# A change to a kernel

A Trainium2 kernel in Tile for eight cores. Each change is traced through the code before it is run; then its result is given, and at the end why.

## The inputs

From the reference program:

~~~python
D_MODEL = 1024
BATCH = 1
SEQ = 512
DEPTH = 2
D_MIX = D_MODEL
CHUNK = 128
A_GROUPS = 4
A_WIDTH = D_MIX // 4
A_HEAD = A_WIDTH // A_GROUPS
B_GROUPS = 4
B_WIDTH = D_MIX // 4
CONV_W = 3
C_HEADS = 4
C_WIDTH = D_MIX // 2
C_HEAD = C_WIDTH // C_HEADS
ROPE_BASE = 10000.0
D_PROJ = 2 * A_WIDTH + 3 * B_WIDTH + 4 * C_WIDTH
D_FF = 2816
MACARON = 0.5
EPS = 1e-6
kernel_name = "hybrid_gmlp_shortconv_retention_macaron"
_drawn_inputs = setup_float32
def setup_float32(seed: int = 0) -> dict:
    key = jax.random.key(0)
    ks = jax.random.split(key, 18)
    f32 = jnp.float32
    def w(k, shape, fan_in):
        return jax.random.normal(k, shape, f32) * (fan_in ** -0.5)
    def gain(k, shape):
        return 1.0 + 0.1 * jax.random.normal(k, shape, f32)
    return {
        "x": jax.random.normal(ks[0], (BATCH, SEQ, D_MODEL), f32),
        "ffn1_norm": gain(ks[1], (DEPTH, D_MODEL)),
        "ffn1_w_gate": w(ks[2], (DEPTH, D_MODEL, D_FF), D_MODEL),
        "ffn1_w_up": w(ks[3], (DEPTH, D_MODEL, D_FF), D_MODEL),
        "ffn1_w_down": w(ks[4], (DEPTH, D_FF, D_MODEL), D_FF),
        "mix_norm": gain(ks[5], (DEPTH, D_MODEL)),
        "w_in": w(ks[6], (DEPTH, D_MODEL, D_PROJ), D_MODEL),
        "gmlp_v_norm": gain(ks[7], (DEPTH, A_WIDTH)),
        "gmlp_w_s": w(ks[8], (DEPTH, A_GROUPS, CHUNK, CHUNK), CHUNK),
        "gmlp_b_s": 1.0 + 0.1 * jax.random.normal(ks[9], (DEPTH, A_GROUPS, CHUNK), f32),
        "conv_w": w(ks[10], (DEPTH, CONV_W, B_WIDTH), CONV_W),
        "ret_gn": gain(ks[11], (DEPTH, C_WIDTH)),
        "w_out": w(ks[12], (DEPTH, D_MIX, D_MODEL), D_MIX),
        "ffn2_norm": gain(ks[13], (DEPTH, D_MODEL)),
        "ffn2_w_gate": w(ks[14], (DEPTH, D_MODEL, D_FF), D_MODEL),
        "ffn2_w_up": w(ks[15], (DEPTH, D_MODEL, D_FF), D_MODEL),
        "ffn2_w_down": w(ks[16], (DEPTH, D_FF, D_MODEL), D_FF),
        "final_norm": gain(ks[17], (D_MODEL,)),
    }
def setup_float32(seed=0):
    import zlib
    import numpy as np
    out = dict(_drawn_inputs(seed))
    spreads = {}
    factors = {}
    for name, (base, spread) in spreads.items():
        noise = np.random.default_rng([zlib.crc32(name.encode()), seed]).standard_normal(out[name].shape)
        drawn = base * np.exp(spread * noise) if base else spread * noise
        out[name] = __import__('jax').numpy.asarray(drawn.astype(out[name].dtype))
    for name, factor in factors.items():
        out[name] = (out[name] * factor).astype(out[name].dtype)
    return out
def setup_inputs():
    return {k: jnp.asarray(v).astype(jnp.bfloat16) for k, v in setup_float32(0).items()}
~~~

## The kernel

This version passes the check below. Parts that the changes do not touch are left out, as marked.

~~~python
import contextlib
import math
import ml_dtypes
import numpy as np
import concourse.bass as bass
from concourse import mybir
BF = mybir.dt.bfloat16
F32 = mybir.dt.float32
ALU = mybir.AluOpType
ACT = mybir.ActivationFunctionType
SYNC = mybir.DependencyInfo(mybir.DependencyClass.Sync, mybir.DependencyReason.DATA)
NCORE = 8
S, D, FF = 512, 1024, 2816
FL = FF // NCORE
DEPTH = 2
NCH = 4
KT = D // 128
EPS = 1e-6
# ... lines 19 to 29 left out
def _consts():
    ident = np.eye(128, dtype=np.float64)
# ... lines 32 to 54 left out
    one = np.ones((128, 1))
    first = np.concatenate([ident, sel, 0.5 * sel, one], axis=1)
# ... lines 57 to 62 left out
def _const_f32():
# ... lines 64 to 66 left out
    neghalf = np.full((128, 1), -0.5)
# ... lines 68 to 101 left out
RAW = (0, 1, 2, 4, 5)
SPLIT = (0, 1, 2, 3)
# ... lines 104 to 111 left out
class Bank:
    def __init__(self, cls, shape, dtype):
        self.cls, self.shape, self.dtype = cls, shape, dtype
        self.left, self.t, self.idx, self.end, self.used = 0, None, None, 0.0, {}
# ... lines 116 to 118 left out
class Sched:
    def __init__(self):
        self.nodes = []
        self.ctx = ("init", 0)
    def add(self, eng, dur, deps, fn=None, banks=(), chain=True, tmin=0.0, stage=None, kind=None):
        n = Node()
        n.kind = kind or eng
        n.ctx = self.ctx
        n.eng, n.dur, n.fn, n.banks, n.chain, n.tmin, n.stage = eng, dur, fn, banks, chain, tmin, stage
        n.deps = [d for d in deps if d is not None]
        n.succ, n.end, n.start, n.idx = [], None, None, len(self.nodes)
        for d in n.deps:
            d.succ.append(n)
        for b in banks:
            b.left += 1
        self.nodes.append(n)
        return n
    def run(self, classes, alloc):
# ... lines 137 to 163 left out
        while left:
# ... lines 165 to 191 left out
            if pick is None:
# ... lines 193 to 196 left out
                for n in order:
                    if n.start is None and any(b.idx is not None for b in n.banks):
                        print("READY held", n.fn.__qualname__, n.stage, [(d.fn.__qualname__ if d.fn else None, d.start) for d in n.deps])
            assert pick is not None, "schedule deadlock"
            t, n = pick
            if n.eng == "PE" and self.fill_after.end is not None:
                f = max(free_t.get("PE", 0.0), self.fill_after.end + 1.0)
# ... lines 204 to 219 left out
            if n.fn is not None:
# ... lines 221 to 223 left out
                print("NODE", eng_map[n.eng], round(n.start, 3), round(n.end, 3), n.fn.__qualname__.split(">.")[-2][:-2] if False else n.fn.__qualname__.replace("kernel.<locals>.", ""), q0, q1, n.stage)
# ... lines 225 to 229 left out
                if not s.pending:
                    ready.setdefault(s.eng, []).append(s)
            left -= 1
        return max(n.end for n in order)
def kernel(tc, ins, outs):
    nc = tc.nc
# ... lines 236 to 242 stand in the diff
    ca_d = nc.inline_tensor(ca_np, name="const_a")
    cb_d = nc.inline_tensor(cb_np, name="const_b")
    cc_d = nc.inline_tensor(cc_np, name="const_core")
    with contextlib.ExitStack() as es:
        cst = es.enter_context(tc.sbuf_pool(name="cst", bufs=1))
        wts = es.enter_context(tc.sbuf_pool(name="wts", bufs=1))
        wff = es.enter_context(tc.sbuf_pool(name="wff", bufs=3))
        xch = es.enter_context(tc.sbuf_pool(name="xch", bufs=1))
        xrp = es.enter_context(tc.sbuf_pool(name="xrp", bufs=2))
        act = es.enter_context(tc.sbuf_pool(name="act", bufs=1))
        CLASSES = {"mm": 3, "dn": 2, "sm": 3}
# ... lines 254 to 258 left out
        es.enter_context(tc.manual_schedule(engines={EN.PE, EN.Activation, EN.DVE, EN.Pool, EN.SP}))
        sc = Sched()
        sc.rank = main_rank
        add = sc.add
        ca = cst.tile([128, ca_np.shape[1]], BF, name="ca")
        cb = cst.tile([128, cb_np.shape[1]], BF, name="cb")
        neghalf_t = cst.tile([128, 1], F32, name="neghalf")
        cc = cst.tile([128, 132], F32, name="cc")
        ident = ca[:, 0:128]
        sel1 = ca[:, 128:144]
        selh = ca[:, 144:160]
        ones_b = ca[:, 160:161]
        shift = [cb[:, 0:128], cb[:, 128:256], ident]
        halo = [cb[:, 256:384], cb[:, 384:512]]
        csn = cb[:, 512:1024].rearrange("p (c n f) -> p c n f", c=2, n=NCH)
        neghalf = neghalf_t[:]
        decay = cc[:, 0:128]
# ... lines 276 to 282 stand in the diff
        win = [wts.tile([128, KT, PW], BF, name=f"win{l}") for l in range(DEPTH)]
        wout = [wts.tile([128, D], BF, name=f"wout{l}") for l in range(DEPTH)]
        wsn = [cst.tile([128, 128], BF, name=f"wsn{l}") for l in range(DEPTH)]
        wsT = [cst.tile([128, 128], BF, name=f"wsT{l}") for l in range(DEPTH)]
        bsc = [cst.tile([128, 1], BF, name=f"bsc{l}") for l in range(DEPTH)]
        bsh = [cst.tile([128, 1], F32, name=f"bsh{l}") for l in range(DEPTH)]
        vgB = [cst.tile([128, 32], BF, name=f"vgB{l}") for l in range(DEPTH)]
        cwB = [cst.tile([128, 3, 32], BF, name=f"cwB{l}") for l in range(DEPTH)]
        gnc = [cst.tile([128, 1], BF, name=f"gnc{l}") for l in range(DEPTH)]
# ... lines 292 to 300 stand in the diff
            def fn():
                d = (nc.sync if eng == SP else nc.scalar).dma_start(out=o_() if callable(o_) else o_, in_=i_)
                if paced and last_mm[0] is not None:
                    tc.add_manual_dep(d.ins, last_mm[0].ins.name, SYNC, reason="pace")
            s = add(eng, 0.4 if eng == SP else 0.1, list(deps) + all_loads[-8:-7], fn, tmin=tmin)
            all_loads.append(add(DMA, kb / 331.0, [s], kind="LP" if paced else "LD"))
            return all_loads[-1]
        ld = {}
        W = {}
        def ffn_loads(l, f, after=None, tmin=0.0, gap=0.0, mid=None):
            key = (l, f)
            def get(i):
                def g():
                    if key not in W:
                        W[key] = (
                            wff.tile([128, KT, 2, FL], BF, name="wgu"),
                            wff.tile([128, 3, D], BF, name="wd"),
                        )
                    return W[key][i]
                return g
            paced = tmin > 0.0
            out = []
            t = [tmin]
            def one(o_, i_, kb):
                out.append(load(o_, i_, kb, after or (), t[0], paced))
                t[0] += gap
            step = 2 if paced else 4
            for k in range(0, KT, step):
                for i, nm in enumerate(("gate", "up")):
                    src = ins[f"{f}_w_{nm}"][l].rearrange("(k p) f -> p k f", p=128)
                    one((lambda i=i, k=k: get(0)()[:, k:k + step, i, :]), src[:, k:k + step, :], 90 * step)
            if mid:
                mid()
            src = ins[f"{f}_w_down"][l]
            one(lambda: get(1)()[:, 0, :], src[0:128, :], 262)
            one(lambda: get(1)()[:, 1, :], src[128:256, :], 262)
# ... lines 337 to 350 stand in the diff
        def mix_win_load(l, deps=(), tmin=0.0, paced=False):
            def get():
                if wraw[l] is None:
                    wraw[l] = wts.tile([128, 3328], BF, name="wraw")
                return wraw[l]
            out = []
            npc = 2
            w_ = 3328 // npc
            for j in range(npc):
                out.append(load((lambda j=j: get()[:, j * w_:(j + 1) * w_]),
                                ins["w_in"][l, :, j * w_:(j + 1) * w_], 852 / npc, deps, tmin + j * 1.5, paced))
            ld["win", l] = out
        def mix_small_loads(l, tmin=0.0, paced=False):
            out = []
            def one(o_, i_, kb):
                out.append(load(o_, i_, kb, (), tmin, paced))
            one(wsn[l][:], ins["gmlp_w_s"][l, bass.ds(hd, 1)].rearrange("o t s -> (o t) s"), 64)
            one(bsc[l][:], ins["gmlp_b_s"][l, bass.ds(hd, 1)].rearrange("o (t u) -> (o t) u", u=1), 16)
            one(vgB[l][:], ins["gmlp_v_norm"][l:l + 1, bass.ds(pid * 32, 32)].to_broadcast([128, 32]), 32)
            one(gnc[l][64:128, :], ins["ret_gn"][l, bass.ds(pid * 64, 64)].rearrange("(p u) -> p u", u=1), 16)
            one(cwB[l][:], ins["conv_w"][l:l + 1, :, bass.ds(pid * 32, 32)].to_broadcast([128, 3, 32]), 96)
            one(wout[l][0:32, :], ins["w_out"][l, bass.ds(pid * 32, 32), :], 64)
            one(wout[l][32:64, :], ins["w_out"][l, bass.ds(pid * 32 + 256, 32), :], 64)
            one(wout[l][64:128, :], ins["w_out"][l, bass.ds(pid * 64 + 512, 64), :], 128)
            ld["small", l] = out
        coll = [None]
        sem_i = [0]
        def exchange(out_ap, in_ap, **kw):
            s_ = coll[0].sems[sem_i[0]]
            sem_i[0] += 1
            inc = coll[0].remote_dma_broadcast_einops(out_ap, in_ap, remote_sem=s_, **kw)
            coll[0].wait_inc(s_, inc, acquire=[out_ap])
        def add_exchange(deps, fn, kb=262):
            tr = add(POOL, 0.12, deps, fn)
            return add(DMA, 0.73 * kb / 262, [tr])
        def mix_win_stage(l, eng):
            def parts():
# ... lines 388 to 414 left out
            for i, sz in enumerate(sizes):
                ne = nc.vector if eng == DVE else nc.gpsimd
                dur = 0.07 + sz / 3840.0 if eng == DVE else 0.06 + sz / 1000.0
                def fn(i=i, ne=ne):
                    o_, i_, _ = parts()[i]
                    ne.tensor_copy(o_, i_)
                done.append(add(eng, dur, ld["win", l], fn, chain=False))
            ld["winx", l] = [add_exchange(
                done, (lambda c=c: exchange(win[l][:, :, c:c + 320], wst[l][:, :, c:c + 320],
                                            rearrange="R p S c -> S p R c")), 655) for c in (0, 320)]
        def mix_small_prep(l):
            bk = Bank("sm", [128, 128], BF)
            tmp = cst.tile([128, 128], BF, name=f"wstmp{l}")
            a = add(PE, 0.1, [ld["small", l][0], ld["ca"]],
                    lambda: nc.tensor.transpose(bk.t[:], wsn[l][:], ident), [bk])
            b_ = add(ACTE, 0.16, [a], lambda: nc.scalar.mul(tmp[:], bk.t[:], 0.5), [bk])
            c = add(POOL, 0.3, [b_], lambda: nc.gpsimd.affine_select(
                out=wsT[l][:], in_=tmp[:], pattern=[[1, 128]], compare_op=ALU.is_ge,
                fill=0.0, base=0, channel_multiplier=-1))
            d = add(DVE, 0.07, [ld["small", l][1]],
                    lambda: nc.vector.tensor_scalar(bsh[l][:], bsc[l][:], 0.5, None, ALU.mult))
            e = add(DVE, 0.07, [ld["small", l][3]],
                    lambda: nc.vector.tensor_copy(gnf[l][64:128, :], gnc[l][64:128, :]))
            f = add(DVE, 0.4, [e, ld["small", l][7]], lambda: nc.vector.tensor_scalar(
                wout[l][64:128, :], wout[l][64:128, :], gnf[l][64:128, :], None, ALU.mult))
            ld["prep", l] = [c, d, f] + ld["small", l]
# ... lines 441 to 448 stand in the diff
            def tr():
                for i in range(i0, i1):
                    nc.tensor.transpose(bk.t[:, i - i0, :], g8[:, i, :], ident[0:8, 0:8])
            p_ = add(PE, 0.06 * (i1 - i0), deps + [ld["ca"]], tr, [bk])
            return add(DVE, 0.1, [p_], lambda: nc.vector.tensor_copy(gT[:, i0:i1, :], bk.t[:]), [bk])
        gain0_n = gains(0, 2, [ld["g0"]])
        gainf_n = add(DVE, 0.07, [gain0_n], lambda: nc.vector.tensor_copy(gTf[:], gT[:, 0, :]))
        xready = {}
# ... lines 457 to 463 stand in the diff
            sc.ctx = ("init", n)
            T = {}
            def sq():
                T["junk"] = act.tile([128, D], BF, name="junk", tag=f"ob{n}")
                T["ss"] = tile("ss", [128, 1], F32, n)
                nc.scalar.activation(T["junk"][:], xs[n][:], ACT.Square, accum_out=T["ss"][:])
            a = add(ACTE, 1.04, [ld["x", n]], sq)
            def ms():
                T["ms"] = tile("ms", [128, 1], F32, n)
                nc.vector.tensor_scalar(T["ms"][:], T["ss"][:], 1.0 / D, EPS, ALU.mult, ALU.add)
            b = add(DVE, 0.07, [a], ms)
            def rs():
                rs0[n] = tile("rs", [128, 1], F32, n)
                nc.gpsimd.tensor_tensor(rs0[n][:], T["ms"][:], neghalf, ALU.pow)
            c = add(POOL, 0.51, [b, nh_n], rs)
            rready[0, n] = [c]
            evs = []
            for q in range(4):
                bk = Bank("dn" if n == 0 and q >= 2 else "sm", [128, 2, 128], BF)
                def tr(q=q, bk=bk):
                    for k in range(2):
                        o = (2 * q + k) * 128
                        nc.tensor.transpose(bk.t[:, k, :], xs[n][:, o:o + 128], ident)
                e = add(PE, 0.2, [ld["x", n], ld["ca"]], tr, [bk])
                def ev(q=q, bk=bk):
                    if q < 3:
                        nc.vector.tensor_tensor(
                            xT0[n][:, 2 * q:2 * q + 2, :], bk.t[:],
                            gT[:, 0, 2 * q:2 * q + 2].unsqueeze(2).to_broadcast([128, 2, 128]), ALU.mult)
                    else:
                        for k in range(2):
                            nc.scalar.activation(xT0[n][:, 2 * q + k, :], bk.t[:, k, :], ACT.Copy,
# ... lines 496 to 514 stand in the diff
            last_mm[0] = nc.tensor.matmul(*a, **k)
        def ffn(b, n, l, f):
            T = {}
            stage = ("main", b, n)
            woven = (b, n) == (0, 0)
            bx = Bank("mm", [128, 2, 96], F32)
            bg = Bank("mm", [128, 2, 128], F32)
            bu = Bank("mm", [128, 2, 128], F32)
            first = list(xready[b, n])
            pcs = ld[l, f]["gu"]
            q_ = len(pcs) // 2
            def g_x(k0):
                def fn():
                    w = W[l, f][0]
                    for k in range(k0, k0 + 2):
                        mm(bx.t[:], xT_k(b, n, k), w[:, k, :, 256:352], start=(k == 0), stop=(k == KT - 1))
                return fn
            def g_w(bk, wi, j, k0):
                def fn():
                    w = W[l, f][0]
                    for k in range(k0, k0 + 4):
                        mm(bk.t[:, j, :], w[:, k, wi, j * 128:(j + 1) * 128], xT_k(b, n, k),
                           start=(k == 0 and (j == 0 or not woven)), stop=(k == KT - 1 and (j == 1 or not woven)))
                return fn
            def wblock(bk, wi, prev):
                for j in range(2):
                    for k0 in (0, 4):
                        prev = [add(PE, 0.268, prev + pcs[0:(k0 // 4 + 1) * q_], g_w(bk, wi, j, k0), [bk],
                                    chain=False, stage=stage)]
                return prev
            def xblock(prev):
                for k0 in range(0, KT, 2):
                    prev = [add(PE, 0.2, prev + pcs[0:(k0 // 4 + 1) * q_], g_x(k0), [bx], chain=False, stage=stage)]
                return prev
            if woven:
                halves = {}
                p_ = first
                for h_ in range(2):
# ... lines 553 to 555 left out
                    for wi, bk_ in ((0, bg), (1, bu)):
                        for j in range(2):
                            p_ = [add(PE, 0.268, p_ + pcs[0:(h_ + 1) * q_], g_w(bk_, wi, j, 4 * h_), [bk_],
                                      chain=False, stage=stage)]
# ... lines 560 to 584 left out
            else:
# ... lines 586 to 595 left out
                rB = add(ACTE, 0.16, [rbm], f_rB, [bR])
                def f_gs():
                    T["gs"] = tile("gs", [128, 2, 128], F32, n)
                    nc.vector.tensor_tensor(T["gs"][:], bg.t[:], T["rB"][:].unsqueeze(1).to_broadcast([128, 2, 128]),
                                            ALU.mult)
                gs = add(DVE, 0.335, pg + [rB], f_gs, [bg])
                sg = add(ACTE, 0.31, [gs], silu)
            pu = pu0 if woven else wblock(bu, 1, pg)
            hh = add(DVE, 0.335, pu + [sg], lambda: nc.vector.tensor_tensor(
                get_h()[:, 0:2, :], T["sg"][:], bu.t[:], ALU.mult), [bu])
# ... lines 606 to 608 left out
            d = ld[l, f]["d"]
            partial_out(b, n, (2, 0, 1), lhs, {2: [h2, d[2]], 0: [hh, d[0]], 1: [hh, d[1]]}, False,
                        (lambda: rs_ap(b, n)) if b in RAW else None, rready.get((b, n), []))
        def partial_out(b, n, ks, lhs, kdeps, whole, scale=None, sdeps=()):
# ... lines 613 to 615 left out
            for j in range(2):
                bk = Bank("dn", [128, 512], F32)
                prev = []
                for i, kk in enumerate(ks):
                    def fn(j=j, i=i, kk=kk, bk=bk):
                        a, w = lhs(kk)
                        mm(bk.t[:], a, w[:, j * 512:(j + 1) * 512], start=(i == 0), stop=(i == len(ks) - 1))
                    prev = [add(PE, 0.265, prev + kdeps[kk], fn, [bk])]
                def cp(o, w, e, j=j, bk=bk):
                    def fn():
                        if "ob" not in T:
                            T["ob"] = act.tile([128, D], BF, name=f"ob{n}", tag=f"ob{n}")
                        dst, src = T["ob"][:, j * 512 + o:j * 512 + o + w], bk.t[:, o:o + w]
                        if scale is None:
                            nc.vector.tensor_copy(dst, src) if e == DVE else nc.scalar.copy(dst, src)
                        elif e == DVE:
                            nc.vector.tensor_scalar(dst, src, scale(), None, ALU.mult)
                        else:
# ... lines 634 to 640 stand in the diff
                    xs_.append(add_exchange(cps, lambda j=j: exchange(
                        recv[n][:, j * 512:(j + 1) * 512], T["ob"][:, j * 512:(j + 1) * 512],
                        rearrange="R (S a) f -> S (R a) f"), 131))
                    cps = []
            if not xs_:
                xs_.append(add_exchange(cps, lambda: exchange(recv[n][:], T["ob"][:], rearrange="R (S a) f -> S (R a) f")))
            reduce_norm(b, n, xs_)
        carry = {}
        def mixer(b, n, l):
            T = {}
            stage = ("main", b, n)
            b1 = Bank("mm", [128, 256], F32)
            b2 = Bank("mm", [128, 384], F32)
            first = list(xready[b, n]) + ld["winx", l]
            def group(bk, c0, c1, k0):
                def fn():
                    lh = xTg[n][:].rearrange("p R k r -> p (R k r)").rearrange("p (r k) -> p r k", k=KT)
                    for k in range(k0, k0 + 2):
                        mm(bk.t[:], lh[:, :, k], win[l][:, k, c0:c1], start=(k == 0), stop=(k == KT - 1))
                return fn
            pq = first
            for k0 in range(0, KT, 2):
                pq = [add(PE, 0.265, pq, group(b1, 0, 256, k0), [b1], chain=False, stage=stage)]
            pv = pq
            for k0 in range(0, KT, 2):
                pv = [add(PE, 0.395, pv, group(b2, 256, 640, k0), [b2], chain=False, stage=stage)]
            raw = b in RAW
            rs_ = rsg[b % 2][n][:] if raw else 1.0
            rr = rready.get((b, n), [])
# ... lines 670 to 673 left out
            qk = add(ACTE, 0.265 + ap, pq + rr, f_qk, [b1])
            def f_t12():
                T["t12"] = tile("t12", [128, 2, 4, 64], BF, n)
                nc.vector.tensor_tensor(T["t12"][:], T["qk"][:].unsqueeze(1).to_broadcast([128, 2, 4, 64]),
                                        csn[:, :, n, :].unsqueeze(2).to_broadcast([128, 2, 4, 64]), ALU.mult)
            t12 = add(DVE, 0.337, [qk, ld["cb"]], f_t12)
# ... lines 680 to 686 left out
            def f_vb():
                T["vb"] = tile("vb", [128, 128], BF, n)
                nc.scalar.activation(T["vb"][:], b2.t[:, 0:128], ACT.Copy, scale=rs_)
            vb = add(ACTE, 0.16 + ap, pv + rr, f_vb, [b2])
# ... lines 691 to 693 left out
            sgg = add(ACTE, 0.11 + ap, pv + rr, f_sg, [b2])
            def f_ab():
                T["ab"] = tile("ab", [128, 192], BF, n)
                nc.scalar.activation(T["ab"][:], b2.t[:, 192:384], ACT.Copy, scale=rs_)
            ab = add(ACTE, 0.215 + ap, pv + rr, f_ab, [b2])
            def f_x2():
                T["x2"] = tile("x2", [128, 96], BF, n)
                nc.scalar.activation(T["x2"][:], T["ab"][:, 0:96], ACT.Square, scale=math.sqrt(0.044715))
            x2 = add(ACTE, 0.173, [ab], f_x2)
            bT = Bank("sm", [128, 2, 128], BF)
            def f_tr():
                for q in range(2):
                    nc.tensor.transpose(bT.t[:, q, :], T["rot"][:, q, :, :], ident)
            tr = add(PE, 0.14, [rot], f_tr, [bT])
# ... lines 708 to 710 left out
            qkT = add(ACTE, 0.265, [tr], f_qkT, [bT])
            bS = Bank("sm", [128, 128], F32)
            scr = add(PE, 0.07, [qkT], lambda: nc.tensor.matmul(
                bS.t[:], T["qkT"][:, 1, :], T["qkT"][:, 0, :], start=True, stop=True), [bS])
            def f_scm():
                T["scm"] = tile("scm", [128, 128], BF, n)
                nc.vector.tensor_tensor(T["scm"][:], bS.t[:], decay, ALU.mult)
            scm = add(DVE, 0.2, [scr, ld["cc"]], f_scm, [bS])
            kvn = None
            prev = carry.get((b, n - 1))
            if n < NCH - 1:
# ... lines 722 to 728 stand in the diff
                def f_sf():
                    T["sf"] = tile("sf", [128, 128], BF, n)
                    if n == 0:
                        nc.vector.tensor_copy(T["sf"][:], bK.t[:])
                    else:
                        nc.vector.scalar_tensor_tensor(T["sf"][:], prev["T"]["sf"][:], gamc, bK.t[:], ALU.mult, ALU.add)
                sf = add(DVE, 0.2 if n == 0 else 0.265, [kv, ld["cc"]] + ([prev["sf"]] if n else []), f_sf, [bK])
                kvn = (sf, sf)
            bR = Bank("sm", [128, 128], F32)
            def f_pr():
                nc.tensor.matmul(bR.t[:], T["scm"][:], T["vb"][:], start=True, stop=(n == 0))
                if n > 0:
                    nc.tensor.matmul(bR.t[:], T["qkT"][:, 0, :], prev["T"]["sf"][:], start=False, stop=True)
            pr = add(PE, 0.14, [scm, vb] + ([prev["sb"]] if n else []), f_pr, [bR])
            def f_st():
                T["st"] = tile("st", [128, 6], F32, n)
                nc.vector.bn_stats(T["st"][:], bR.t[:])
            def f_mv():
                T["mv"] = tile("mv", [128, 2], F32, n)
# ... lines 748 to 754 stand in the diff
            def f_yt():
                T["yt"] = tile("yt", [128, 64], F32, n)
                nc.vector.scalar_tensor_tensor(T["yt"][:], bR.t[:, 0:64], T["mv"][:, 0:1], T["sgg"][:],
                                               ALU.subtract, ALU.mult)
            def get_y():
                if "y" not in T:
                    T["y"] = tile("y", [128, 128], BF, n)
                return T["y"]
            def f_yc():
# ... lines 764 to 773 stand in the diff
            def f_t4():
                T["t4"] = tile("t4", [128, 96], BF, n)
                nc.vector.scalar_tensor_tensor(T["t4"][:], T["x2"][:], 1.0, T["ab"][:, 0:96], ALU.add, ALU.mult)
            def f_z3():
                T["z3"] = tile("z3", [128, 3, 32], BF, n)
                nc.gpsimd.tensor_tensor(T["z3"][:], T["z"][:].unsqueeze(1).to_broadcast([128, 3, 32]), cwB[l][:], ALU.mult)
# ... lines 780 to 782 left out
            def f_z2():
                T["z2"] = tile("z2", [128, 96], F32, n)
                nc.vector.scalar_tensor_tensor(T["z2"][:], T["th"][:], 1.0, T["ab"][:, 0:96], ALU.add, ALU.mult)
            def f_st2():
                T["st2"] = tile("st2", [128, 6], F32, n)
                nc.vector.bn_stats(T["st2"][:], T["z2"][:, 32:96])
            def f_mv2():
                T["mv2"] = tile("mv2", [128, 2], F32, n)
# ... lines 791 to 797 stand in the diff
            def f_vn():
                T["vn"] = tile("vn", [128, 32], F32, n)
                nc.vector.scalar_tensor_tensor(T["vn"][:], T["z2"][:, 32:64], T["mv2"][:, 0:1], vgB[l][:],
                                               ALU.subtract, ALU.mult)
# ... lines 802 to 815 stand in the diff
            bA = Bank("sm", [128, 32], F32)
            pa = add(PE, 0.05, [vnb] + ld["prep", l], lambda: nc.tensor.matmul(
                bA.t[:], wsT[l][:], T["vnb"][:], start=True, stop=True), [bA])
            ya = add(DVE, 0.163, [pa, z2], lambda: nc.vector.scalar_tensor_tensor(
                get_y()[:, 0:32], bA.t[:], bsh[l][:], T["z2"][:, 0:32], ALU.add, ALU.mult), [bA])
            bB = Bank("sm", [128, 32], F32)
# ... lines 822 to 827 left out
            cv = add(PE, 0.14, [z3, ld["cb"], ld["ca"]] + ([prev["z3"]] if n else []), f_cv, [bB])
            yb = add(DVE, 0.1, [cv, ab], lambda: nc.vector.tensor_tensor(
                get_y()[:, 32:64], bB.t[:], T["ab"][:, 96:128], ALU.mult), [bB])
# ... lines 831 to 833 left out
            bY = Bank("sm", [128, 128], BF)
            yTt = add(PE, 0.07, [ya, yb, yc], lambda: nc.tensor.transpose(bY.t[:], T["y"][:], ident), [bY])
# ... lines 836 to 838 left out
            yT = add(ACTE, 0.16, [yTt], f_yT, [bY])
            partial_out(b, n, (0,), lambda kk: (T["yT"][:], wout[l][:]), {0: [yT] + ld["prep", l]}, True)
        def reduce_norm(b, n, parts):
            T = {}
            sel = sel1 if b % 3 == 1 else selh
            bA = Bank("sm", [128, 128], F32)
            np_ = KT // len(parts)
# ... lines 846 to 849 left out
            red = [add(PE, 0.185 / len(parts), [p_], (lambda j=j: f_red(j)), [bA]) for j, p_ in enumerate(parts)]
            def f_xr():
                T["xr"] = xrp.tile([128, 128], F32, name=f"xres{n}")
                nc.vector.tensor_tensor(T["xr"][:], bA.t[:], xres[n][:], ALU.add)
                xres[n] = T["xr"]
# ... lines 855 to 857 left out
                T["sq"] = tile("sq", [128, 128], BF, n)
                nc.scalar.activation(T["sq"][:], T["xr"][:], ACT.Square)
            sq = add(ACTE, 0.2, [xr], f_sq)
            last = b == NBLK - 1
            raw = b + 1 in RAW
            def f_xg():
                T["xg"] = act.tile([128, KT, 16], BF if raw or last else F32, name=f"xg{n}", tag=f"xg{n}")
                xo = T["xg"][:]
                if raw:
                    xo = xo.rearrange("p k r -> p (k r)").rearrange("p (r k) -> p k r", k=KT)
# ... lines 868 to 870 left out
            xg = add(DVE if raw or last else POOL, 0.2 if raw or last else 0.36, [xr, gains_n, gain0_n], f_xg)
# ... lines 872 to 882 left out
                    nc.tensor.matmul(bB.t[:], T["sq"][:, k * 16:(k + 1) * 16], ones_b, start=(k == 0), stop=(k == KT - 1))
            if last and n in SPLIT:
                ss = add(PE, 0.2, [sq], f_ssk, [bB])
            else:
                sk = add(DVE, 0.2, [sq], f_sk)
                ss = add(PE, 0.1, [sk], lambda: nc.tensor.matmul(
                    bB.t[:], T["sk"][:], ones_b, start=True, stop=True), [bB])
            def f_ms():
                T["ms"] = tile("ms2", [16, 1], F32, n)
                nc.vector.tensor_scalar(T["ms"][:], bB.t[:], 1.0 / D, EPS, ALU.mult, ALU.add)
            ms = add(DVE, 0.07, [ss], f_ms, [bB])
            def f_rs():
                T["rs"] = tile("rs2f" if raw or last else "rs2", [16, 1], F32 if raw or last else BF, n)
                nc.gpsimd.tensor_tensor(T["rs"][:], T["ms"][:], neghalf[0:16, :], ALU.pow)
            rs = add(POOL, 0.51, [ms], f_rs)
            if raw:
                rready[b + 1, n] = [add_exchange(
                    [rs], lambda: exchange(rsg[(b + 1) % 2][n][:], T["rs"][:], repeat="R a f -> S (R a) f"), 40)]
                return
            if not last:
                bC = Bank("sm", [128, 16], F32)
                bc = add(PE, 0.14, [rs], lambda: nc.tensor.matmul(
                    bC.t[:], T["rs"][:].to_broadcast([16, 128]), ident[0:16, 0:16], start=True, stop=True), [bC])
                def f_xn():
                    T["xn"] = tile("xn", [128, KT, 16], BF, n)
                    xo = T["xn"][:]
                    xo = xo.rearrange("p k r -> p (k r)").rearrange("p (r k) -> p k r", k=KT)
                    nc.vector.tensor_tensor(xo, T["xg"][:], bC.t[:].unsqueeze(1).to_broadcast([128, KT, 16]), ALU.mult)
                xn = add(DVE, 0.2, [bc, xg], f_xn, [bC])
                xready[b + 1, n] = [add_exchange(
                    [xn], lambda: exchange(xTg[n][:], T["xn"][:], repeat="R p k r -> S p R k r"))]
                return
            cps = []
            for q in range(2):
                bk = Bank("sm", [16, 512], BF)
                def f_tr(q=q, bk=bk):
                    for k in range(4):
                        nc.tensor.transpose(bk.t[:, k * 128:(k + 1) * 128], T["xg"][:, 4 * q + k, :], ident)
                def f_cp(q=q, bk=bk):
                    if "fo" not in T:
                        T["fo"] = act.tile([16, D], BF, name="fo", tag=f"ob{n}")
                    dst = T["fo"][:, q * 512:(q + 1) * 512]
                    if q:
                        nc.vector.tensor_scalar(dst, bk.t[:], T["rs"][:], None, ALU.mult)
                    else:
                        nc.scalar.activation(dst, bk.t[:], ACT.Copy, scale=T["rs"][:])
                t_ = add(PE, 0.31, [xg], f_tr, [bk])
# ... lines 930 to 942 stand in the diff
        ld["g"].append(load(g8[:, 6, :], ins["final_norm"].rearrange("(k p) -> k p", p=128), 4))
        mix_win_load(0)
# ... lines 945 to 952 stand in the diff
        mix_win_stage(0, DVE)
        mix_small_prep(0)
        T0, GAP = 21.0, 2.0
        t = ffn_loads(0, "ffn2", tmin=T0, gap=GAP)
        t = ffn_loads(1, "ffn1", tmin=t, gap=GAP)
        mix_win_load(1, tmin=t, paced=True)
        mix_small_loads(1, tmin=t + 5.0, paced=True)
        sc.ctx = ("main", 3, 3)
# ... lines 961 to 964 left out
        for b in range(NBLK):
            l, w = divmod(b, 3)
            if b == NBLK - 1:
                ffn_loads(1, "ffn2", after=main_nodes[0], tmin=t, gap=GAP)
            n0 = len(sc.nodes)
            for n in range(NCH):
                sc.ctx = ("main", b, n)
                if w == 1:
                    mixer(b, n, l)
# ... lines 974 to 980 stand in the diff
        def filler(where, cnt):
            t_ = pools[where].tile([128, 128], F32, name=f"{where[0]}{where[1]}", tag="t")
            for _ in range(cnt):
                nc.tensor.matmul(t_[:], ident, ident, start=True, stop=True)
        sc.filler, sc.fill_after = filler, ld["ca"]
        total = sc.run(CLASSES, alloc)
        print("modelled", total)
~~~

## The check

Each version is built for the chip and then run in the instruction-level simulator with its race detector on. The run must end, and the outputs must be finite and agree with the reference within bounds. A version can fail by a data race, a semaphore race, a deadlock, NaN or inf, wrong values, a read of memory that it has not written, or a refusal by the build. The simulator fills memory that was never written with NaN and refuses most reads of bytes that still belong to an earlier tile. Tile gives a tile its slot at its first write; tiles of one tag take their slots in the order in which the code first writes them, while other ready work may be reordered; a deadlock over slots is found when the kernel is built.

## Change 1, to the kernel above

~~~diff
--- before.py
+++ after.py
@@ -236,7 +236,6 @@
     G = [list(range(NCORE))]
     pid = nc.sync.partition_id()
     hd = nc.sync.snap(pid // 2)
-    pid_v = nc.vector.partition_id()
     PE, ACTE, DVE, POOL, SP, DMA = "PE", "ACT", "DVE", "POOL", "SP", "DMA"
     NBLK = 3 * DEPTH
     ca_np, cb_np, cc_np = _const_a(), _const_b(), _const_core()
@@ -276,7 +275,8 @@
         zeta = cc[:, 128:129]
         epsc = cc[:, 129:130]
         gamc = cc[:, 130:131]
-        xs = [cst.tile([128, D], BF, name=f"xs{n}") for n in range(NCH)]
+        xs = [cst.tile([128, D], BF, name="xs0")]
+        xown = cst.tile([64, D], BF, name="xown")
         gT = cst.tile([128, 7, KT], BF, name="gT")
         gTf = cst.tile([128, KT], F32, name="gTf")
         g8 = cst.tile([8, 7, 128], BF, name="g8")
@@ -292,9 +292,8 @@
         gnf = [cst.tile([128, 1], F32, name=f"gnf{l}") for l in range(DEPTH)]
         recv = [xch.tile([128, D], BF, name=f"recv{n}") for n in range(NCH)]
         xTg = [xch.tile([128, NCORE, KT, 16], BF, name=f"xTg{n}") for n in range(NCH)]
-        xT0 = [xch.tile([128, KT, 128], BF, name=f"xT0{n}") for n in range(NCH)]
+        xT0 = [xch.tile([128, KT, 128], BF, name="xT00")]
         rsg = [[xch.tile([128, 1], F32, name=f"rsg{i}_{n}") for n in range(NCH)] for i in range(2)]
-        selown = cst.tile([128, 16], BF, name="selown")
         last_mm = [None]
         all_loads = []
         def load(o_, i_, kb, deps=(), tmin=0.0, paced=False, eng=SP):
@@ -337,14 +336,14 @@
             one(lambda: get(1)()[0:96, 2, :], src[256:352, :], 197)
             ld[key] = {"gu": out[0:2 * KT // step], "d": out[2 * KT // step:]}
             return t[0]
-        def load_x(n):
-            ld["x", n] = load(xs[n][:], ins["x"][0, n * 128:(n + 1) * 128, :], 262)
         warm = cst.tile([128, 1], F32, name="warm")
         nh_n = add(DVE, 0.07, [], lambda: nc.vector.memset(neghalf, -0.5))
         warm_n = add(ACTE, 1.4, [nh_n], lambda: nc.scalar.activation(warm[:], neghalf, ACT.Silu))
-        load_x(0)
+        ld["x", 0] = load(xs[0][:], ins["x"][0, 0:128, :], 262)
         ld["ca"] = load(ca[:], ca_d[:], 80)
         ld["g0"] = load(g8[:, 0:2, :], ins["ffn1_norm"].rearrange("l (k p) -> k l p", p=128), 8)
+        ld["xown"] = [load(xown[n * 16:(n + 1) * 16, :], ins["x"][0, bass.ds(pid * 16 + n * 128, 16), :], 33)
+                      for n in range(NCH)]
         GI = [2, 4, 1, 3, 5, 6]
         wraw = [None] * DEPTH
         wst = [None] * DEPTH
@@ -441,8 +440,6 @@
         def tile(nm, shape, dt, n):
             return act.tile(shape, dt, name=f"{nm}{n}")
         sc.ctx = ("init", 60)
-        selown_n = add(DVE, 0.07, [ld["ca"]],
-                       lambda: nc.vector.tensor_copy(selown[:], ca[:, bass.ds(pid_v * 16, 16)]), tmin=7.5)
         sc.ctx = ("init", 0)
         def gains(i0, i1, deps):
             bk = Bank("mm", [128, i1 - i0, KT], BF)
@@ -457,7 +454,7 @@
         rready = {}
         rs0 = [None] * NCH
         def rs_ap(b, n):
-            return rsg[b % 2][n][:] if b else rs0[n][:]
+            return rsg[b % 2][n][:] if b or n else rs0[n][:]
         xres = [None] * NCH
         xres_n = {}
         def init_chunk(n):
@@ -496,19 +493,46 @@
                                                  scale=gTf[:, 2 * q + k:2 * q + k + 1])
                 evs.append(add(DVE if q < 3 else ACTE, 0.34 if q < 3 else 0.5, [e, gain0_n, gainf_n], ev, [bk]))
             xready[0, n] = evs
-            bk2 = Bank("sm", [128, 128], F32)
-            def own():
-                for k in range(KT):
-                    nc.tensor.matmul(bk2.t[:, k * 16:(k + 1) * 16], xs[n][:, k * 128:(k + 1) * 128], selown[:],
-                                     start=True, stop=True)
-            f = add(PE, 0.25, [selown_n, ld["x", n]], own, [bk2], chain=False, stage=("own", n))
-            def cp():
-                t = xrp.tile([128, 128], F32, name=f"xres{n}")
-                nc.vector.tensor_copy(t[:], bk2.t[:])
-                xres[n] = t
-            xres_n[n] = add(DVE, 0.2, [f], cp, [bk2], chain=False, stage=("own", n))
+        def init_own():
+            sc.ctx = ("init", 1)
+            T = {}
+            bk = Bank("dn", [128, KT, 64], BF)
+            def tr(h):
+                for k in range(4 * h, 4 * h + 4):
+                    nc.tensor.transpose(bk.t[:, k, :], xown[:, k * 128:(k + 1) * 128], ident[0:64, 0:64])
+            tr_n = [add(PE, 0.2, ld["xown"] + [ld["ca"]], lambda h=h: tr(h), [bk]) for h in range(2)]
+            def sq():
+                T["junk"] = act.tile([64, D], BF, name="junk", tag="ob1")
+                T["ss"] = act.tile([64, 1], F32, name="ssown")
+                nc.scalar.activation(T["junk"][:], xown[:], ACT.Square, accum_out=T["ss"][:])
+            a = add(ACTE, 1.04, ld["xown"], sq)
+            def ms():
+                T["ms"] = act.tile([64, 1], F32, name="msown")
+                nc.vector.tensor_scalar(T["ms"][:], T["ss"][:], 1.0 / D, EPS, ALU.mult, ALU.add)
+            b_ = add(DVE, 0.07, [a], ms)
+            def rs():
+                T["rs"] = act.tile([64, 1], F32, name="rsown")
+                nc.gpsimd.tensor_tensor(T["rs"][:], T["ms"][:], neghalf[0:64, :], ALU.pow)
+            c = add(POOL, 0.51, [b_, nh_n], rs)
+            for n in range(NCH):
+                sc.ctx = ("init", 1 + n)
+                def cp(n=n):
+                    xres[n] = xrp.tile([128, 128], F32, name=f"xres{n}")
+                    nc.vector.tensor_copy(xres[n][:].rearrange("p (k r) -> p k r", r=16), bk.t[:, :, n * 16:(n + 1) * 16])
+                def xg(n=n):
+                    T["xg", n] = act.tile([128, KT, 16], BF, name=f"xg{n}", tag=f"xg{n}")
+                    xo = T["xg", n][:].rearrange("p k r -> p (k r)").rearrange("p (r k) -> p k r", k=KT)
+                    nc.vector.tensor_tensor(xo, bk.t[:, :, n * 16:(n + 1) * 16],
+                                            gT[:, 0, :].unsqueeze(2).to_broadcast([128, KT, 16]), ALU.mult)
+                if n:
+                    g = add(DVE, 0.2, tr_n + [gain0_n], xg, [bk])
+                    xready[0, n] = [add_exchange(
+                        [g], lambda n=n: exchange(xTg[n][:], T["xg", n][:], repeat="R p k r -> S p R k r"))]
+                    rready[0, n] = [add_exchange(
+                        [c], lambda n=n: exchange(rsg[0][n][:], T["rs"][n * 16:(n + 1) * 16, :], repeat="R a f -> S (R a) f"), 40)]
+                xres_n[n] = add(DVE, 0.2, tr_n, cp, [bk], chain=False, stage=("own", n))
         def xT_k(b, n, k):
-            if b == 0:
+            if b == 0 and n == 0:
                 return xT0[n][:, k, :]
             return xTg[n][:].rearrange("p R k r -> p (R k r)").rearrange("p (r k) -> p r k", k=KT)[:, :, k]
         def mm(*a, **k):
@@ -634,7 +658,7 @@
                             nc.scalar.activation(dst, src, ACT.Copy, scale=scale())
                     return fn
                 prev = prev + list(sdeps)
-                e = DVE if j == 0 else ACTE
+                e = DVE if j == 0 and not whole else ACTE
                 dur = (0.6 if e == DVE else 0.48) if scale is None else (0.66 if e == DVE else 0.57)
                 cps.append(add(e, dur, prev, cp(0, 512, e), [bk]))
                 if b == NBLK - 1 and n in SPLIT:
@@ -722,7 +746,7 @@
                 def f_vz():
                     T["vz"] = tile("vz", [128, 128], BF, n)
                     nc.vector.tensor_scalar(T["vz"][:], T["vb"][:], zeta, None, ALU.mult)
-                vz = add(DVE, 0.11, [vb, ld["cc"]], f_vz)
+                vz = add(DVE, 0.165, [vb, ld["cc"]], f_vz)
                 bK = Bank("sm", [128, 128], F32)
                 kv = add(PE, 0.07, [rot, vz], lambda: nc.tensor.matmul(
                     bK.t[:], T["rot"][:, 1, :, :], T["vz"][:], start=True, stop=True), [bK])
@@ -748,7 +772,7 @@
                 nc.vector.bn_aggr(T["mv"][:], T["st"][:])
             def f_ve():
                 T["ve"] = tile("ve", [128, 1], F32, n)
-                nc.vector.tensor_scalar(T["ve"][:], T["mv"][:, 1:2], epsc, None, ALU.add)
+                nc.gpsimd.tensor_tensor(T["ve"][:], T["mv"][:, 1:2], epsc, ALU.add)
             def f_rc():
                 T["rc"] = tile("rc", [128, 1], F32, n)
                 nc.gpsimd.tensor_tensor(T["rc"][:], T["ve"][:], neghalf, ALU.pow)
@@ -764,10 +788,10 @@
                 nc.vector.tensor_scalar(get_y()[:, 64:128], T["yt"][:], T["rc"][:], None, ALU.mult)
             st = add(DVE, 0.2, [pr], f_st, [bR])
             mv = add(DVE, 0.08, [st], f_mv)
-            ve = add(DVE, 0.13, [mv, ld["cc"]], f_ve)
+            ve = add(POOL, 0.142, [mv, ld["cc"]], f_ve)
             rc = add(POOL, 0.51, [ve], f_rc)
             yt = add(DVE, 0.2, [mv, sgg], f_yt, [bR])
-            yc = add(DVE, 0.105, [yt, rc], f_yc)
+            yc = add(DVE, 0.165, [yt, rc], f_yc)
             def f_z():
                 T["z"] = tile("z", [128, 32], BF, n)
                 nc.gpsimd.tensor_tensor(T["z"][:], T["ab"][:, 128:160], T["ab"][:, 160:192], ALU.mult)
@@ -791,7 +815,7 @@
                 nc.vector.bn_aggr(T["mv2"][:], T["st2"][:])
             def f_ve2():
                 T["ve2"] = tile("ve2", [128, 1], F32, n)
-                nc.vector.tensor_scalar(T["ve2"][:], T["mv2"][:, 1:2], 4.0 * EPS, None, ALU.add)
+                nc.gpsimd.tensor_tensor(T["ve2"][:], T["mv2"][:, 1:2], cc[:, 131:132], ALU.add)
             def f_ra():
                 T["ra"] = tile("ra", [128, 1], F32, n)
                 nc.gpsimd.tensor_tensor(T["ra"][:], T["ve2"][:], neghalf, ALU.pow)
@@ -802,14 +826,14 @@
             def f_vnb():
                 T["vnb"] = tile("vnb", [128, 32], BF, n)
                 nc.scalar.activation(T["vnb"][:], T["vn"][:], ACT.Copy, scale=T["ra"][:])
-            z = add(POOL, 0.16, [ab], f_z)
+            z = add(POOL, 0.2, [ab], f_z)
             t4 = add(DVE, 0.17, [x2, ab], f_t4)
             z3 = add(POOL, 0.323, [z] + ld["prep", l], f_z3)
             th = add(ACTE, 0.175, [t4], f_th)
             z2 = add(DVE, 0.17, [th], f_z2)
             st2 = add(DVE, 0.135, [z2], f_st2)
             mv2 = add(DVE, 0.08, [st2], f_mv2)
-            ve2 = add(DVE, 0.07, [mv2], f_ve2)
+            ve2 = add(POOL, 0.142, [mv2, ld["cc"]], f_ve2)
             ra = add(POOL, 0.51, [ve2], f_ra)
             vn = add(DVE, 0.165, [mv2] + ld["prep", l], f_vn)
             vnb = add(ACTE, 0.213, [vn, ra], f_vnb)
@@ -930,13 +954,13 @@
                 cps.append(add(DVE if q else ACTE, 0.39 if q else 0.57, [t_, rs], f_cp, [bk]))
             fin = xTg[n][:].rearrange("p R k r -> p (R k r)")
             w = D // len(parts)
-            for j in range(len(parts)):
+            for j in reversed(range(len(parts))):
                 src = cps[j:j + 1] if len(parts) == 2 else cps
                 g = add_exchange(src, lambda j=j: exchange(
                     fin[:, j * w:(j + 1) * w], T["fo"][:, j * w:(j + 1) * w], repeat="R a f -> S (R a) f"), 262 / len(parts))
                 add(SP, 0.4, [g], lambda j=j: nc.sync.dma_start(
                     out=outs[0][0, n * 128:(n + 1) * 128, j * w:(j + 1) * w], in_=fin[:, j * w:(j + 1) * w]))
-        ffn_loads(0, "ffn1", mid=lambda: [load_x(n) for n in range(1, NCH)])
+        ffn_loads(0, "ffn1")
         ld["g"] = []
         for i, nm in ((2, "mix_norm"), (4, "ffn2_norm")):
             ld["g"].append(load(g8[:, i:i + 2, :], ins[nm].rearrange("l (k p) -> k l p", p=128), 8))
@@ -945,8 +969,8 @@
         ld["cb"] = load(cb[:], cb_d[:], 262)
         ld["cc"] = load(cc[:], cc_d[bass.ds(pid, 1)].rearrange("o p f -> (o p) f"), 70)
         mix_small_loads(0)
-        for n in range(NCH):
-            init_chunk(n)
+        init_chunk(0)
+        init_own()
         sc.ctx = ("init", 50)
         gains_n = gains(2, 7, ld["g"])
         sc.ctx = ("main", 0, 3)
@@ -974,7 +998,7 @@
                 else:
                     ffn(b, n, l, "ffn1" if w == 0 else "ffn2")
             main_nodes[b] = [q for q in sc.nodes[n0:] if q.eng == PE and q.banks[0].cls in ("mm", "dn")]
-        NS = 2 * NCH * NBLK + NCH * (len(RAW) - 1) + 2 * DEPTH + 2 * len(SPLIT)
+        NS = 2 * (NCH - 1) + 2 * NCH * NBLK + NCH * (len(RAW) - 1) + 2 * DEPTH + 2 * len(SPLIT)
         coll[0] = es.enter_context(
             tc.collective(replica_groups=G, shared_outs=[t_[:] for t_ in recv + xTg + win + rsg[0] + rsg[1]], sems=NS))
         sc.nc = nc
~~~

### Trace

1. The hunks, in the diff's order.
 - `pid_v` is removed.
 - `xs` shrinks to one tile, and `xown` [64, 1024] BF is added.
 - `xT0` shrinks to one tile, and `selown` is removed.
 - `load_x` is removed. `ld["x", 0]` is loaded inline, and four `ld["xown"]` loads are added.
 - The `selown_n` node is removed.
 - `rs_ap` uses `rsg` for block 0 when n>0.
 - The per-chunk own matmuls are replaced by `init_own`: one "dn" bank, tag `ob1`, tags `xg1..3`, new tiles `ssown`, `msown`, `rsown`, and six exchanges into `xTg[1..3]` and `rsg[0][1..3]`. `xT_k` follows.
 - `partial_out`: with `whole`, both halves are evacuated on ACT.
 - `f_ve` and `f_ve2` move to Pool tensor_tensor with a constant column. Several durations change.
 - The final exchange loop is reversed, `mid` is dropped, the init calls change, and `NS` grows by 2*(NCH-1).

2. Removed names. Does anything printed still read `xs[1]`, `xT0[1]`, `rs0[1]` or `selown`? `init_chunk(0)` uses index 0 only. `xT_k` reads `xT0[n]` only for `b == 0 and n == 0`. `rs_ap` reads `rs0[n]` only when b and n are both 0. `selown` and `pid_v` occur only in removed lines. `if mid:` accepts None. Lines left out cannot be checked for these names.

3. The `xown` load. For n=0..3, rows `pid * 16 + n * 128` to +15 go to partitions n*16..n*16+15, so n=3 fills 48..63 and all 64 partitions are written. The loads use the default SP queue, where `pid` was taken. Both transposes and `sq` depend on all four loads.

4. The transposes. `bk.t` is [128, 8, 64] BF, which is 1024 bytes and fits one 2 KiB bank. Each transpose takes a [64,128] input with `ident[0:64, 0:64]` and writes [128,64] at byte offset k*128. The Trainium skill's PSUM page says a 2-byte transpose writes pairs as words and clears the bank's bits. Runs of 64 starting on 4-byte boundaries land in place, and nothing accumulates in this bank, so k=0, k=4 and k=7 all keep their values.

5. `cp` and `xg`. The old residual put token r of feature block k at column k*16+r. The new copy views `xres[n]` as `p (k r)` with r=16, which is the same column. The old selection took rows pid*16.. of chunk n through identity columns, so the values are the same bf16 values. `xg` has one PSUM operand and one SBUF operand on DVE, both [128,8,16], which is legal. `gT[:, 0, :]` is ordered by `gain0_n`. DVE reads the bank only after both `tr_n`, and the two reader kinds are on the same engine.

6. Layout across the exchange. `xo` puts (k, r) at flat r*8+k. `repeat="R p k r -> S p R k r"` places core R at R*128. `xT_k` reads flat (R*16+r)*8+k, which is token R*16+r of the chunk. For R=7, r=15, k=7 the index is 1023, the last element. That agrees with rows R*16+r loaded by core R.

7. The scale. Partition n*16+a of `rsown` holds the rsqrt for token n*128+pid*16+a. The exchange sends 16 rows and `S (R a) f` places them at R*16+a, so all 128 rows of `rsg[0][n]` are filled. The source starts at partition 16, 32 or 48. It is a DMA operand; the engine instructions on these tiles all start at partition 0, as `neghalf[0:64, :]` does. `rready[0, n]` holds this transfer, and `partial_out` passes it as `sdeps`. `f_rB`'s own body is left out. No printed line gives it another source than `rs_ap`.

8. Do the semaphores suffice?
 - Partial sums: 24, plus 4 more because all four last chunks split, gives 28.
 - Blocks preparing 1, 2, 4 and 5 need two each per chunk: 32, taking one xTg send in the left-out lines.
 - Block 2 preparing 3 gives 4. The last block gives 8. `win` gives 4.
 - That totals 76, and the old formula gives 48+16+4+8=76.
 - `init_own` adds 2*3=6, and the new `NS` is 82. Each exchange takes its own semaphore, so no increments mix. 82 stays under the 256 on the core, of which some are reserved.

9. Can a peer overwrite `xTg[1]` for block 1 while block 0 still reads it? The sender's block 1 data follows its reduction, which needs `recv[1]` from all cores. Each core sends that only after its hidden activations, so after its `xTg[1]` matmuls. `rsg[0][1]` is next written for block 2, after block 1's sums. Block 0's scaled copies, its readers in `partial_out`, precede block 0's send. First arrivals go to tiles listed in `shared_outs`, and `acquire=[out_ap]` covers the arrival before reads.

10. Tags and slots.
 - `ob1` is first written by the 64-row junk. The block 0 `ob1` copy waits on `rready[0, 1]`, which follows `sq`, so the order is fixed.
 - `xg1` is first written in `init_own`, and the block 0 one follows the recv exchange that needed it.
 - `xres{n}` has two slots, as before.
 - Could the "dn" banks lock up? `init_chunk(0)` uses two for q=2,3, released after `ev`. The own bank is released after three `xg` and four `cp` nodes. These need only `tr_n`, `gain0_n` and free SBUF slots, none of which need a "dn" bank other than the own bank. With the other bank, `partial_out` can progress j by j. No cycle appears. The scheduler body and `main_rank` are partly left out.

11. Pool additions. `f_ve` reads `T["mv"]` and `epsc`, both F32 in SBUF, which Pool may read. `rc` follows on Pool, and the GPSIMD page warns that consecutive Pool instructions are no barrier across cores. Here each reads its own partitions, and Tile adds the dependency. `f_ve2` reads `cc[:, 131:132]`. The tile is [128, 132] and `cc[:]` is loaded whole, with `ld["cc"]` in the deps, so the bytes are written. Their value comes from `_const_core`, left out. The tile already had that column without a printed reader, and a 4*EPS value there fits but is not shown. A zero would also barely move a variance of ordinary size.

12. The rest. With `whole`, `scale` is None, so ACT uses `nc.scalar.copy` from PSUM to SBUF, legal. Reversed j sends `fo` halves by `cps[j:j+1]` to disjoint columns, and each output DMA depends on its own exchange. All cores take the same order. SBUF shrinks: three `xs` and three `xT0` tiles go and one 2 KiB `xown` comes.

13. No fault follows from the printed lines. The riskiest new access is block 0's read of `xTg[1..3]` through `xT_k`. It closes on `xready[0, n]` together with the (r k) layout of `xo`. Residual doubt is column 131 and the unseen scheduler. The forecast is a pass.

Verdict before the run: it passes the check (chance of passing: 84 in 100).

### Result

The version passed the check.

## Why change 1 passed

A near version read memory that it had not written, or went out of bounds:

~~~text
concourse.bass_interp.WorkerFailure: Worker process crashed during simulation: 1 (exit code 1), 2 (exit code 1), 3 (exit code 1), 4 (exit code 1), 5 (exit code 1), 6 (exit code 1), 7 (exit code 1), 8 (exit code 1)
Worker 1 raised ValueError: xown_145: access pattern [[16384, 4], [1, 16384]] at element offset 0, with 2-byte elements, spans bytes [0, 32768) of each partition, counted from the tensor's first byte there, but the tensor's bytes there are [0, 2048). On trn2 a run past the end does not wrap into the next partition: it lands on whatever is allocated after the tensor in the same one. Keep the access inside the tensor, or allocate one tensor that covers the whole range
[cut]
~~~

From that version to this one:

~~~diff
--- before.py
+++ after.py
@@ -343,7 +343,6 @@
         ld["ca"] = load(ca[:], ca_d[:], 80)
         ld["g0"] = load(g8[:, 0:2, :], ins["ffn1_norm"].rearrange("l (k p) -> k l p", p=128), 8)
-        ld["xown"] = load(xown[:].rearrange("(n r) d -> n r d", r=16),
-                          ins["x"][0].rearrange("(n c r) d -> n c r d", c=NCORE, r=16)[:, bass.ds(pid, 1)].rearrange(
-                              "n o r d -> n (o r) d"), 131)
+        ld["xown"] = [load(xown[n * 16:(n + 1) * 16, :], ins["x"][0, bass.ds(pid * 16 + n * 128, 16), :], 33)
+                      for n in range(NCH)]
         GI = [2, 4, 1, 3, 5, 6]
         wraw = [None] * DEPTH
@@ -502,10 +501,10 @@
                 for k in range(4 * h, 4 * h + 4):
                     nc.tensor.transpose(bk.t[:, k, :], xown[:, k * 128:(k + 1) * 128], ident[0:64, 0:64])
-            tr_n = [add(PE, 0.2, [ld["xown"], ld["ca"]], lambda h=h: tr(h), [bk]) for h in range(2)]
+            tr_n = [add(PE, 0.2, ld["xown"] + [ld["ca"]], lambda h=h: tr(h), [bk]) for h in range(2)]
             def sq():
                 T["junk"] = act.tile([64, D], BF, name="junk", tag="ob1")
                 T["ss"] = act.tile([64, 1], F32, name="ssown")
                 nc.scalar.activation(T["junk"][:], xown[:], ACT.Square, accum_out=T["ss"][:])
-            a = add(ACTE, 1.04, [ld["xown"]], sq)
+            a = add(ACTE, 1.04, ld["xown"], sq)
             def ms():
                 T["ms"] = act.tile([64, 1], F32, name="msown")
~~~

The place most easily broken is the load of this core's rows into `xown`, a [64, 1024] bf16 tile with 2048 bytes in each partition.

The near version wrote it with one DMA through `xown[:].rearrange("(n r) d -> n r d", r=16)`. Its dim 0 steps 16 rows, 16 × 1024 = 16384 elements, with count 4; the inner `r d` merges into one run of 16 × 1024 = 16384. That is the message's `[[16384, 4], [1, 16384]]`. The run covers 32768 bytes where the tensor has 2048, so the simulator refused it.

The message states the deciding rule: a run past the end of the tensor stays in the same partition. The Trainium skill's page "DMA: Bandwidth & Descriptors" agrees, and adds that a DMA takes its SBUF partition from dim 0 alone.

This version writes `xown[n * 16:(n + 1) * 16, :]` in four loads. Each has 16 partitions in dim 0 and 1024 elements, exactly 2048 bytes, inside each. Blocks 0–15, 16–31, 32–47 and 48–63 fill all 64 partitions from rows `pid * 16 + n * 128`. On a chip the near version would likely overwrite neighbouring bytes; not run.

The trace in hindsight. The forecast was right. Step 3 decided the `xown` risk: it follows the four row ranges into partitions 0 to 63, though it does not state the dim-0 rule. No step's conclusion is false; step 7 only misnames a caller, since it is `ffn` that passes `rready.get((b, n), [])` to `partial_out` as `sdeps`. Recounted: 28 + 32 + 4 + 8 + 4 = 76 exchanges, plus 6 gives `NS` = 82; the last `xT_k` index is (7 × 16 + 15) × 8 + 7 = 1023; the own bank holds 8 × 64 × 2 = 1024 bytes.

Steps 2, 7, 8, 10 and 11 leaned in part on left-out lines (`f_rB`, one xTg send, the scheduler body, column 131). The pass settles that the slots do not lock up, since a deadlock over slots is found when the kernel is built, and, for the simulator, that column 131 gives results within the bounds; its exact value stays unshown.

To carry over. When a load is gathered into blocks of partitions of one SBUF tile, check that only dim 0 of the SBUF-side pattern moves across partitions, and that later dims stay within the row's bytes; otherwise use one DMA per block.
